# A change to a kernel

A Trainium2 kernel in raw Bass. Each change is traced through the code before it is run; then its result is given, and at the end why.

## The inputs

From the reference program:

~~~python
D_MODEL = 1024
BATCH = 1
SEQ = 512
DEPTH = 1
CHUNK = 64
Q_BLOCK = 128
EPS = 1e-6
SB_HEADS = 8
SB_HEAD_DIM = 64
SB_WIDTH = SB_HEADS * SB_HEAD_DIM
MLA_HEADS = 8
MLA_NOPE_DIM = 64
MLA_ROPE_DIM = 32
MLA_V_DIM = 64
MLA_Q_LORA = 384
MLA_KV_LORA = 256
MLA_QK_DIM = MLA_NOPE_DIM + MLA_ROPE_DIM
MLA_WIDTH = MLA_HEADS * MLA_V_DIM
ROPE_THETA = 10000.0
N_BRANCH = 2
IN_SPLIT_SIZES = (SB_WIDTH, SB_WIDTH, SB_WIDTH, SB_WIDTH,
                  MLA_Q_LORA, MLA_KV_LORA, MLA_ROPE_DIM, MLA_WIDTH,
                  N_BRANCH * D_MODEL)
IN_COLS = sum(IN_SPLIT_SIZES)
DEPTH_2 = 2
N_MIXERS = 2
N_HEADS = 16
HEAD_DIM = D_MODEL // N_HEADS
CONV_WIDTH = 3
D_FF = 4 * D_MODEL
PLE_DIM = 256
N_ATTN = (DEPTH_2 + 1) // 2
N_CONV = DEPTH_2 // 2
RMS_EPS = 1e-6
NEG_INF = -1e30
_drawn_inputs = setup_inputs
def setup_inputs(seed=0):
    out = dict(first_inputs(seed))
    for name, value in second_inputs(seed + 1).items():
        if name != "x":
            out[name + "_2"] = value
    return out
def setup_inputs(seed=0):
    import zlib
    import numpy as np
    out = dict(_drawn_inputs(seed))
    spreads = {}
    factors = {'norm_in_g': 8.0, 'b_gate': 5.283, 'q_norm_g': 8.0, 'kv_norm_g': 8.0, 'norm_f_g': 4.138}
    for name, (base, spread) in spreads.items():
        noise = np.random.default_rng([zlib.crc32(name.encode()), seed]).standard_normal(out[name].shape)
        drawn = base * np.exp(spread * noise) if base else spread * noise
        out[name] = __import__('jax').numpy.asarray(drawn.astype(out[name].dtype))
    for name, factor in factors.items():
        out[name] = (out[name] * factor).astype(out[name].dtype)
    return out
~~~

## The kernel

This version passes the check below. Parts that the changes do not touch are left out, as marked.

~~~python
from contextlib import ExitStack
import concourse.bass as bass
import numpy as np
from concourse import mybir
F32 = mybir.dt.float32
F32R = mybir.dt.float32r
ALU = mybir.AluOpType
ACT = mybir.ActivationFunctionType
AX = mybir.AxisListType.X
P = 128
S = 512
D = 1024
KT = D // P
TT = S // P
HD = 64
SB_HEADS = MLA_HEADS = 8
FOX_HEADS = 16
QK = 96
ROPE = 32
Q_LORA, KV_LORA = 384, 256
D_FF = 4096
CHUNK = 64
EPS = 1e-6
FREE = 1
MASKED = -float(2.0 ** 100)
SOFTPLUS_LINEAR = 20.0
UNIT = 2048
# ... lines 28 to 33 stand in the diff
    for name, n in CONST_COLS.items():
        out[name] = slice(at, at + n)
        at += n
    return out, at
def constants():
    cols, width = const_offsets()
    c = np.zeros((P, width), np.float32)
    row, col = np.arange(P)[:, None], np.arange(P)[None, :]
    c[:, cols["ident"]] = np.eye(P)
    c[:, cols["tri"]] = np.where(row >= col, -1.0, 0.0)
    c[:, cols["negones"]] = -1.0
    c[:, cols["ones"]] = 1.0
    c[:, cols["strict"]] = np.where(row < col, 1.0, 0.0)
    c[:, cols["sbmask"]][:, P:2 * P] = np.where(row < col, 0.0, MASKED)
    c[:, cols["foxmask"]][:, P:2 * P] = np.where(col <= row, 0.0, MASKED)
    c[:, cols["mlamask"]][:, P:2 * P] = np.where(col // CHUNK <= row // CHUNK, 0.0, MASKED)
    for h in range(FOX_HEADS):
        c[h, cols["sel"].start + h] = 1.0
        c[32 + h, cols["sel"].start + h] = 1.0
    half = ROPE // 2
    inv_freq = (np.float32(10000.0) ** (-np.arange(half, dtype=np.float32) / np.float32(half))).astype(np.float32)
    ang = np.arange(S, dtype=np.float32)[None, :] * inv_freq[:, None]
    cos, sin = np.cos(ang), np.sin(ang)
    c[0:64, cols["rope"]] = 1.0
    c[64:96, cols["rope"]] = np.concatenate([cos, cos])
    c[96:128, cols["rope"]] = np.concatenate([-sin, sin])
# ... lines 60 to 64 left out
UNIT_GROUPS = [
    ("sb_qk", 4, 2, 1), ("sb_v", 2, 4, 1), ("sb_gate", 2, 2, 1),
# ... lines 67 to 76 left out
EXTRA_TILES = {"sb_qk": 2 + KT, "fox_v": 1, "fox_out": 2, "conv_out": 2}
FILLERS = ("ple_first0", "ple_second0", "ple_first1", "ple_second1")
class UnitTable:
    def __init__(self):
# ... lines 81 to 87 left out
        for name, n, tiles, dmas in UNIT_GROUPS:
# ... lines 89 to 91 left out
            for _ in range(n):
                self.tile.append(t)
                self.filler.append(name in FILLERS)
                t += tiles
# ... lines 96 to 99 left out
        self.tiles = t
class Place:
    def __init__(self, tab, name, j, i=0, per=0, passes=1, ahead=0):
        assert per % 2 == 0
        self.tab, self.i, self.per, self.passes = tab, i, per, passes
        self.at = tab.first[name] + j + ahead
        self.slot = self.at % 2
        self.exists = self.at < tab.count
        self.u = self.at + per * i
    @property
    def filler(self):
        return isinstance(self.u, int) and self.tab.filler[self.u]
    @property
    def split_cols(self):
        return slice(UNIT // 2, UNIT) if self.filler else slice(0, UNIT)
    @property
    def raw_cols(self):
        return slice(0, UNIT // 2) if self.filler else slice(0, UNIT)
    def column(self, column, v):
        step = 0
        if self.passes > 1 and self.per:
            step = column[v + self.per] - column[v]
            assert all(column[v + self.per * n] == column[v] + step * n for n in range(self.passes))
        return column[v] + step * self.i
    @property
    def landed(self):
        return self.column(self.tab.landed, self.at)
    @property
    def tile(self):
        return self.column(self.tab.tile, self.at)
    @property
    def bank(self):
        assert self.passes == 1 or not self.per or (self.tab.tile[self.at + self.per] - self.tab.tile[self.at]) % 4 == 0
        return self.tab.tile[self.at] % 4
    @property
    def freed(self):
        if self.at < 2:
            return None
        return self.tab.end[self.at - 2] if self.passes == 1 else self.column(self.tab.tile, self.at - 1)
    @property
    def half_freed(self):
        return self.tab.end[self.at - (4 if self.tab.filler[self.at - 2] else 2)]
# ... lines 142 to 149 left out
def hybrid_block_kernel(nc, ins, out):
    tab = UnitTable()
    ccols, cwidth = const_offsets()
    ctx = ExitStack()
    with ctx:
        def sb(name, shape, dt=F32):
            return ctx.enter_context(nc.sbuf_tensor(name, shape, dt))
        def sem(name):
            return ctx.enter_context(nc.semaphore(name))
# ... lines 159 to 165 left out
        consts = sb("consts", [P, KEPT])
# ... lines 167 to 173 left out
        work = sb("work", [P, 32 * S])
# ... lines 175 to 179 left out
        gains = sb("gains", [P, 160])
# ... lines 181 to 186 left out
        banks = [ctx.enter_context(nc.psum_tensor(f"bank{i}", [P, S], F32)) for i in range(8)]
        x_stash = nc.dram_tensor("x_stash", [P, KT * S], F32, kind="Internal").ap()
        ident = consts[:, ccols["ident"]]
        ones = consts[:, ccols["ones"]]
        rope = consts[:, ccols["rope"]]
        strict = consts[:, ccols["strict"]]
        rest = {name: work[:, 10 * S + at.start - KEPT:10 * S + at.stop - KEPT] for name, at in ccols.items()
                if at.start >= KEPT}
        G_NORM2, G_CONV = 0, 96
        G_IN, G_F, G_BGATE, G_Q, G_KV = 120, 128, 136, 152, 155
        vec_raw = work[:, 8 * S:8 * S + 2 * P].rearrange("p (a n) -> p a n", a=2)
        def wt(i):
            return work[:, bass.ds(i * S, S)]
        X = 24
        def col(c):
# ... lines 202 to 208 stand in the diff
        half_hi = sem("half_hi")
        half_split = sem("half_split")
        out_scaled = sem("out_scaled")
        tile_done = sem("tile_done")
        tile_read = sem("tile_read")
        const_split = sem("const_split")
# ... lines 215 to 264 left out
                "part_ready", "summed", "w_exp", "w_masked", "negmax", "exp", "normed", "pt_hi", "pt_ready",
                "out", "gathered", "o_hi", "o_ready", "step")}
        block = ctx.enter_context(nc.Block())
        def by_k(w):
            return w.rearrange("(k p) n -> p k n", p=P)
        w_in = by_k(ins["w_in"][0])
        attn_in = by_k(ins["w_attn_in_2"][0])
# ... lines 272 to 277 stand in the diff
                       "fox": ("scores", "out", "gathered")}
        HI_STEPS = {"sb": (3, 5), "mla": (3, 3), "fox": (4, 6)}
        def qk_main(a):
            return head_qk[:, a, :]
        def qk_spare(a):
            return act_b[:, a // 2, 4 + a % 2, :]
        def qk_parts(kind, hh):
            return (qk_main, qk_spare)[hh ^ (kind == "mla")]
        PE_ORDER = "z0 z1 z2 g0 t0 z3 g1 t1 z4 g2 t2 z5 g3 t3 z6 g4 t4 v0 z7 g5 t5 t6 g6 t7 g7 v1"
        ACT_ORDER = "e0 s1 e1 e2 p0 e3 p1 e4 p2 e5 p3 e6 s2 p4 e7 p5 w0 p6 p7"
# ... lines 288 to 290 left out
        ACT_LAST = ("e0 e1 s1 e2 p0 e3 w0 o0 p1 e4 o1 p2 e5 o2 p3 e6 s2 p4 e7 p5 o3 p6 p7",
                    "e0 e1 s1 e2 p0 e3 p1 o4 e4 p2 e5 o5 p3 e6 p4 o6 e7 p5 p6 p7")
        DVE_LAST = ("m0 m1 n0 n1 m2 s1 m3 p0 n2 o0 p1 m4 n3 m5 o1 p2 n4 p3 n5 o2 m6 n6 m7 p4 g0 n7 p5 s2 o3 p6 p7 g1",
                    "m0 m1 n0 n1 m2 s1 m3 p0 n2 p1 o4 m4 n3 m5 p2 n4 o5 p3 n5 m6 n6 m7 p4 g0 o6 n7 p5 p6 p7 g1")
        ACT_MLA_LAST = "e0 s1 e1 e2 p0 e3 p1 e4 p2 e5 p3 e6 p4 e7 p5 w0 o0 o1 p6 p7 o2"
        DVE_MLA_LAST = "m0 m1 n0 s1 m2 n1 p0 m3 n2 p1 m4 n3 p2 m5 n4 p3 m6 n5 n6 m7 p4 g0 n7 p5 o0 p6 o1 p7 x0 x1 o2 g1"
        EARLY_OUT = {"mla": 3, "fox": 7}
        def steps(order):
            return [(w[0], int(w[1:])) for w in order.split()]
        TILES = {"sb": dict(q=0, k=4, v=8, gate=12), "mla": dict(q=8, k=16, v=28, gate=24), "fox": dict(q=0, k=8, v=16)}
# ... lines 301 to 313 left out
        def head_values(kind, i, hh):
            width = (FOX_HEADS if kind == "fox" else SB_HEADS) * HD
            v = work[:, TILES[kind]["v"] * S:TILES[kind]["v"] * S + TT * width].rearrange("p (a n) -> p a n", a=TT)
            return v[:, :, bass.ds(2 * HD * i + hh * HD, HD)]
        decay_parts = ssum[0:48, :]
        def output_tile(kind, i):
            return wt(TILES[kind]["k"] + 2 * i if kind == "mla" else TILES[kind]["q"] + i)
# ... lines 321 to 327 stand in the diff
        POOL_ADDS = range(1, 4)
        NORM_ORDER = "m0 a0 m1 m2 l0 m3 l1 m4 l2 a4 l3 w0 m5 a5 l4 m6 a6 l5 m7 a7 l6 l7 w1"
        OUT_X, OUT_E, EG = 8, X, 16
        def token_major(at):
            return work[:, at * S:(at + KT) * S].rearrange("p (a n) -> p a n", a=TT)
        def valid(kt):
            return slice(kt * P, S)
# ... lines 335 to 343 left out
        def _(sp):
            def load(pl, dst, src, first=True):
                if first and pl.at >= 2:
                    sp.wait_ge(w_split, pl.u - 1)
                    sp.nop(nofuse=True)
                sp.dma_start(dst, src).then_inc(raw_landed[pl.slot], 16)
            def loop(name, passes, per, source, k=KT, n=256):
                with sp.Fori(0, passes) as i:
# ... lines 352 to 375 stand in the diff
                         attn_in[:, :, 3 * D:3 * D + FOX_HEADS]).then_inc(late_landed, 16)
            with sp.Fori(1, 2) as i:
                for j in range(2):
                    pl = Place(tab, "sb_qk", j, i, 2, 2)
                    sp.wait_ge(w_split, pl.u - 1)
                    sp.nop(nofuse=True)
                    sp.dma_start(slot_of(pl.slot, KT, 256), w_in_cols(SB_Q)(i, j)).then_inc(raw_landed[pl.slot], 16)
            sp.wait_ge(in_ready, KT)
            sp.dma_start(x_stash, work[:, X * S:(X + KT) * S]).then_inc(stash_saved, 16)
# ... lines 385 to 393 left out
            o_sb = by_k(ins["w_o_sb"][0])
# ... lines 395 to 397 left out
            sp.wait_ge(tile_read, tab.end[tab.first["c_rope"]])
            sp.dma_start(tmp[96:112, 2, :], tmp[80:96, 2, :]).then_inc(rope_swapped, 16)
            sp.dma_start(tmp[112:128, 2, :], tmp[64:80, 2, :]).then_inc(rope_swapped, 16)
            def spread():
                sp.wait_ge(rope_k, 1)
                sp.wait_ge(tile_read, tab.end[tab.first["o_sb"] + 1])
                for h in range(MLA_HEADS):
                    at = TILES["mla"]["k"] + h
                    sp.dma_start(work[64:96, at * S:(at + 1) * S], tmp[64:96, 2, :]).then_inc(rope_spread, 16)
            q_up = ins["w_q_up"][0].rearrange("(k p) n -> p k n", p=P)
# ... lines 408 to 418 left out
            kv_up = ins["w_kv_up"][0].rearrange("(k p) n -> p k n", p=P)
# ... lines 420 to 422 left out
            loop("gate1", 2, 2, w_in_cols(GATES + D))
            o_mla = by_k(ins["w_o_mla"][0])
            loop("o_mla", 1, 2, lambda i, j: o_mla[:, :, 512 * j:512 * j + 512], k=4, n=512)
            sp.wait_ge(ATT["mla"]["o_ready"], MLA_HEADS // 2)
            sp.dma_start(work[:, X * S:(X + KT) * S], x_stash).then_inc(stash_back, 16)
            w_out = by_k(ins["w_out"][0])
            loop("w_out", 2, 2, lambda i, j: w_out[:, :, bass.ds(512 * i + 256 * j, 256)])
            def mlp(layer):
                up = by_k(ins["w_mlp_up_2"][layer])
                down = ins["w_mlp_down_2"][layer].rearrange("(c k p) n -> p c k n", p=P, k=KT)
                chunks = D_FF // D
                def source(i, j):
                    if j < 4:
                        return up[:, :, bass.ds(D * i + 256 * j, 256)]
                    return down[:, bass.ds(i, 1), :, 256 * (j - 4):256 * (j - 3)].rearrange("p a k n -> p (a k) n")
                loop(f"mlp{layer}", chunks, 8, source)
            def embedding(layer):
                sp.dma_start(work[:, 16 * S:18 * S].rearrange("p (a n) -> p a n", a=TT),
                             ins["p_2"][layer, 0].rearrange("(a p) n -> p a n", p=P)).then_inc(p_landed, 16)
            def embed_project(name, layer, j):
                proj = ins["w_ple_proj_2"][layer].rearrange("(k p) n -> p k n", p=P)
                pl = Place(tab, name, 0)
                load(pl, slot_of(pl.slot, 2, 512), proj[:, :, 512 * j:512 * j + 512])
            def embed_gate(layer):
                gate = by_k(ins["w_ple_gate_2"][layer])
                loop(f"ple_gate{layer}", 2, 2, lambda i, j: gate[:, :, bass.ds(512 * i + 256 * j, 256)])
            def load_qk(pl, pair):
                for b in range(2):
                    load(pl, slot_of(pl.slot, KT, 256)[:, :, b * P:(b + 1) * P],
                         attn_in[:, :, bass.ds(b * D + P * pair, P)], first=b == 0)
            for j in range(2):
                load_qk(Place(tab, "fox_qk", j), j)
            loop("fox_v", 2, 2, lambda i, j: attn_in[:, :, bass.ds(2 * D + 512 * i + 256 * j, 256)])
            with sp.Fori(0, 3) as i:
                for j in range(2):
                    load_qk(Place(tab, "fox_qk_next", j, i, 2, 3), 2 + 2 * i + j)
            fox_out = by_k(ins["w_attn_out_2"][0])
            def load_out(pl, j):
                for part in range(2):
                    rows = slice(4 * part, 4 * part + 4)
                    load(pl, slot_of(pl.slot, KT, 256)[:, rows, :], fox_out[:, rows, 256 * j:256 * j + 256],
                         first=part == 0)
# ... lines 465 to 467 left out
            sp.wait_ge(ATT["fox"]["staged"], 3 * FOX_HEADS)
# ... lines 469 to 476 left out
            sp.wait_ge(x_ready, 3 * KT)
            embedding(1)
            def conv_source(i, j):
                part, half = j % 3, j // 3
                return conv_in[:, :, bass.ds((D, 2 * D, 0)[part] + 512 * i + 256 * half, 256)]
            loop("conv_in", 2, 6, conv_source)
            conv_out = by_k(ins["w_conv_out_2"][0])
# ... lines 484 to 488 left out
            for a in range(TT):
                for half in range(2) if a == TT - 1 else (slice(None),):
                    cols = half if a < TT - 1 else slice(half * D // 2, (half + 1) * D // 2)
                    sp.wait_ge(out_tile, 2 * a + (2 if a < TT - 1 else half + 1))
                    sp.dma_start(out[0, a * P:(a + 1) * P, cols], token_major(OUT_X)[:, a, cols]).then_inc(out_saved, 16)
            sp.wait_ge(out_saved, 16 * (TT + 1))
        @block.tensor
        def _(pe):
# ... lines 497 to 501 left out
            def empty(tile, m=0):
                if not isinstance(tile, int) or tile + m >= 4:
                    pe.wait_ge(tile_read, tile + m - 3)
# ... lines 505 to 510 left out
            def unit(pl, k_tiles, width, m_tiles, x, ready=None, by_tile=False, start=0, whole=None, first_m=0, late=None):
# ... lines 512 to 516 left out
                for k, m in order:
                    if late and (k, m) == order[-2]:
                        late()
                    if ready and m == 0:
                        pe.wait_ge(ready[0], ready[1] + k + 1)
                    if k == 0:
                        empty(pl.tile, m)
# ... lines 524 to 530 stand in the diff
                for part, (pl, half) in enumerate(((a, 0), (b, 0), (a, 1), (b, 1))):
                    if part in halved:
# ... lines 533 to 539 stand in the diff
                        if part == 3 and k == KT // 2 + 1:
                            statistics(KT)
                        if pl is a:
                            pe.wait_ge(in_ready, ready + k + 1)
                        for m in range(2):
                            c = k * 256 + m * P
                            three(bank(pl, m)[:, :], [weights(pl, hl, c, c + P) for hl in (0, 1)],
                                  [from_a(hl, k) for hl in (0, 1)], k == 0, k == KT - 1,
                                  tile_done if k == KT - 1 else None)
            def beside(pl, share, read=None, ready=None):
# ... lines 550 to 552 left out
                if ready:
                    pe.wait_ge(ready, share + 1)
                for m in range(2):
                    c = share * 256 + m * P
                    three(banks[6 + m][:, :], [weights(pl, hl, c, c + P) for hl in (0, 1)],
                          [from_a(hl, share) for hl in (0, 1)], share == 0, share == KT - 1,
                          tile_done if share == KT - 1 else None)
            def unit_tokens(pl, k_tiles, x, cols, rhs):
                pe.wait_ge(w_split, pl.u + 1)
                for a in range(TT):
                    empty(pl.tile, a)
                    for k in range(k_tiles):
                        three(bank(pl, a)[:, 0:cols], [x(hl, k)[:, a * P:(a + 1) * P] for hl in (0, 1)],
                              [rhs(hl, k) for hl in (0, 1)], k == 0, k == k_tiles - 1,
                              tile_done if k == k_tiles - 1 else None)
# ... lines 568 to 573 left out
            def project(name, passes, x, ready=None, first=0):
                with pe.Fori(first, passes) as i:
                    for j in range(2):
                        unit(Place(tab, name, j, i, 2, passes), KT, 256, 2, x, ready if j == 0 else None, by_tile=j == 1)
            def project_normed(name, x, ready=None, first=0):
                for j in range(first, 4):
                    unit(Place(tab, name, j), KT, 256, 2, x, ready if j == 0 else None, by_tile=j == 3,
                         late=begin_statistics if j == 3 else None)
            def statistics(tiles):
                sum_over_features(tiles, tiles).then_inc(stat_done, 1)
# ... lines 584 to 591 left out
            def sum_over_features(tiles, summed):
# ... lines 593 to 597 left out
                n.add("squares", tiles)
                return nc.tensor.matmul(banks[7][:, :], ones, ssum[:, :], start=True, stop=summed == tiles)
            def turn_rstd():
                pe.wait_ge(rstd_ready, n["stat"])
                for a in range(TT):
                    mm = nc.tensor.matmul(banks[7][:, a:a + 1], rstd[0:1, a * P:(a + 1) * P], ones[0:1, 0:1],
                                          start=a == 0, stop=a == TT - 1)
                mm.then_inc(rstd_turned, 1)
                n.add("turned")
# ... lines 607 to 624 stand in the diff
                pl = Place(tab, "sb_v", j)
                unit_tokens(pl, KT, from_a, 256, lambda hl, k: weights(pl, hl, k * 256, (k + 1) * 256))
            for j in range(2):
                unit(Place(tab, "sb_gate", j), KT, 256, 2, from_a)
            A = ATT["sb"]
            pe.wait_ge(tile_read, tab.end[tab.first["sb_gate"] + 1])
# ... lines 631 to 672 left out
            for m, rows in ((0, P), (1, ROPE)):
                empty(pl.tile, m)
                for k in range(KT):
                    c = k * 160 + m * P
                    three(bank(pl, m)[0:rows, :], [weights(pl, hl, c, c + rows) for hl in (0, 1)],
                          [from_a(hl, k) for hl in (0, 1)], k == 0, k == KT - 1, tile_done if k == KT - 1 else None)
# ... lines 679 to 693 left out
            for h in range(MLA_HEADS):
                empty(pl.tile, TT + h)
                for k in range(2):
                    c = k * 1024 + h * P
                    three(bank(pl, TT + h)[0:HD, :], [weights(pl, hl, c, c + HD) for hl in (0, 1)],
                          [kv_latents(hl, k) for hl in (0, 1)], k == 0, k == 1, tile_done if k == 1 else None)
            def softmax_attention(kind, heads, width):
                A = ATT[kind]
                mask = maskr[:, MASK[kind], :]
                def scores(i, s):
# ... lines 704 to 707 left out
                    cols = max((j + 1) * P, 2 * P)
                    dst = banks[s % 3][:, 0:cols]
                    for pass_, (a, b) in enumerate(((0, 2), (0, 3), (1, 2))):
                        nc.tensor.matmul(dst, qk(a)[0:width, j * P:(j + 1) * P], qk(b)[0:width, 0:cols],
                                         start=pass_ == 0, stop=False)
                    if kind == "fox":
                        nc.tensor.matmul(dst, onesr[:, :], decay_row[:, hh, 0:cols], start=False, stop=False)
# ... lines 715 to 718 left out
                def turn(i, s):
# ... lines 720 to 722 left out
                    for b in range(s % TT + 1):
                        tr = nc.tensor.transpose(banks[3 + s % 2][:, b * P:(b + 1) * P],
                                                 tmp[:, s % 4, b * P:(b + 1) * P], ident)
                    tr.then_inc(A["turned"], 1)
# ... lines 727 to 734 left out
                def two_pairs(i, orders=(PE_ORDER, PE_ORDER)):
                    for a in range(2):
                        for what, s in steps(orders[a]):
                            if what != "g":
                                {"z": scores, "t": turn, "v": values}[what](2 * i + a, s)
                            elif orders is PE_LAST:
# ... lines 741 to 755 left out
            first_units("fox_qk", n["in"])
            n.add("in", KT)
            tile = tab.extra["fox_v"]
            empty(tile)
            for k in range(KT):
                three(banks[tile % 4][0:FOX_HEADS, :], [wf[:, hl, k, :] for hl in (0, 1)],
                      [from_a(hl, k) for hl in (0, 1)], k == 0, k == KT - 1, tile_done if k == KT - 1 else None)
# ... lines 763 to 769 left out
            def mixer_out(name, layer, x, ready):
                tile = tab.extra[name]
                pe.wait_ge(p_landed, 16 * (layer + 1))
                for k in range(2):
                    empty(tile)
                    for a in range(TT):
                        c = 16 * S + a * 256 + k * P
                        tr = nc.tensor.transpose(banks[tile % 4][:, a * P:(a + 1) * P], work[:, c:c + P], ident)
                    tr.then_inc(tile_done, 1)
                    tile += 1
                if layer == 0:
                    for share in range(EARLY_OUT["fox"], KT):
                        beside(Place(tab, name, 0), share, ready=ready[0])
                    project_normed(name, x, first=1)
                else:
                    project_normed(name, x, ready)
                embed_project(f"ple_first{layer}", layer)
            def embed_project(name, layer):
# ... lines 788 to 790 left out
                for m in range(4):
                    if m == 1:
                        end_statistics()
                    empty(pl.tile, m)
                    for k in range(2):
                        c = pl.split_cols.start + k * 512 + m * P
                        three(bank(pl, m)[:, :], [weights(pl, hl, c, c + P) for hl in (0, 1)],
                              [head_qk[:, 2 * hl + k, :] for hl in (0, 1)], k == 0, k == 1, tile_done if k == 1 else None)
            def mlp(layer):
                chunks = D_FF // D
# ... lines 801 to 803 left out
                def chunk(i, first=False, last=False):
                    if first:
                        first_units(name, base)
# ... lines 807 to 817 left out
            def embed_gate(layer):
                embed_project(f"ple_second{layer}", layer)
                first_units(f"ple_gate{layer}", n.add("in", KT) - KT)
# ... lines 821 to 827 left out
                def turn_x(tiles):
                    for _ in range(tiles):
                        turn_out(X + next(x_tiles))
                def turn_addend(tiles):
                    for _ in range(tiles):
# ... lines 833 to 836 left out
                turn_x(3)
                unit(pl, KT // 2, 256, 2, from_a, whole=KT)
                turn_x(3)
                unit(pl, KT, 256, 2, from_a, start=KT // 2)
                turn_x(2)
# ... lines 842 to 850 left out
            def turn_out(at):
# ... lines 852 to 854 left out
                for a in range(TT):
                    tr = nc.tensor.transpose(banks[4 + t % 3][:, a * P:(a + 1) * P], wt(at)[:, a * P:(a + 1) * P], ident)
                tr.then_inc(out_turned, 1)
            def token_statistics(before_last):
# ... lines 859 to 861 left out
                for part, squares in enumerate((ssum[:, :], sq[:, done % 2, :], sq[:, (done - 1) % 2, :])):
                    if part == 2:
                        before_last()
                    if part:
                        pe.wait_ge(sq_done, done - 2 + part)
# ... lines 867 to 880 left out
        def _(act):
# ... lines 882 to 884 left out
            def split(pl):
                if not pl.exists:
                    return
                act.wait_ge(raw_landed[pl.slot], pl.landed)
                if pl.freed is not None:
                    act.wait_ge(tile_done, pl.freed)
                nc.scalar.activation(wsp[:, pl.slot, 0, pl.split_cols], raw[:, pl.slot, pl.raw_cols], ACT.Copy)\
                    .then_inc(w_hi, 1)
            def split_half(name, j, half):
                pl = Place(tab, name, j)
                cols = slice(half * UNIT // 2, (half + 1) * UNIT // 2)
                act.wait_ge(raw_landed[pl.slot], pl.landed)
                act.wait_ge(tile_done, pl.freed if half else pl.half_freed)
                nc.scalar.activation(wsp[:, pl.slot, 0, cols], raw[:, pl.slot, cols], ACT.Copy)\
                    .then_inc(w_hi if half else half_hi, 1)
# ... lines 900 to 931 left out
            def make_rstd(dst, width):
                act.wait_ge(stat_done, n.add("stat"))
                nc.scalar.activation(dst, banks[7][:, :], ACT.Ln, bias=eps[:, :], scale=1.0 / width).then_inc(ln_done, 1)
# ... lines 935 to 958 left out
            def stage(kind, i, hh, first=False):
                A = ATT[kind]
                qk = qk_parts(kind, hh)
                rows = QK if kind == "mla" else HD
# ... lines 963 to 966 left out
                if moved(kind, hh):
                    at = sum(HI_STEPS[kind]) * i + HI_STEPS[kind][0]
# ... lines 969 to 971 left out
                    act.wait_ge(A["stage_hi"], at + 2)
                    q, k, scale = moved_rows("q"), moved_rows("k"), 1.0
                nc.scalar.activation(qk(0)[0:rows, :], q, ACT.Copy, scale=scale).then_inc(A["stage_hi"], 1)
                nc.scalar.activation(qk(2)[0:rows, :], k, ACT.Copy).then_inc(A["stage_hi"], 1)
# ... lines 976 to 1059 left out
            for m in range(TT + MLA_HEADS):
                act.wait_ge(tile_done, pl.tile + m + 1)
# ... lines 1062 to 1137 left out
            def embed_out(name, j, m0):
                pl = Place(tab, name, 0)
                for m in (m0, m0 + 1):
                    act.wait_ge(tile_done, pl.tile + m + 1)
                    nc.scalar.activation(wt(4 * j + m), banks[(pl.bank + m) % 4][:, :], ACT.Copy).then_inc(tile_read, 1)
            def mixer_end(name, layer):
# ... lines 1144 to 1148 left out
                make_rstd(rstd[:, :], D)
# ... lines 1150 to 1152 left out
            def mlp(layer):
                chunks = D_FF // D
                name = f"mlp{layer}"
                def chunk(i, first=False, last=False):
                    for j in range(8):
                        if first and j == 0:
                            ahead(name, 1)
                            make_rstd(rstd[:, :], D)
                        elif not (first and j == 1):
                            ahead(name, j, i, 8, chunks)
                        for m in range(2):
# ... lines 1164 to 1168 left out
                            elif last:
# ... lines 1170 to 1181 left out
                make_rstd(rstd[:, :], D)
# ... lines 1183 to 1185 left out
            def take_out(k, at):
                t = n.add("turned_out") - 1
                act.wait_ge(out_turned, t + 1)
                nc.scalar.activation(token_major(at)[:, :, k * P:(k + 1) * P],
                                     banks[4 + t % 3][:, :].rearrange("p (a n) -> p a n", a=TT), ACT.Copy)\
                    .then_inc(out_taken, 1)
            def embed_gate(layer):
                name = f"ple_gate{layer}"
                for j in range(4):
                    if j == 0:
                        ahead(name, 1)
                        make_rstd(rstd[:, :], D)
                        table("sigmoid_and_others")
                    elif j > 1:
# ... lines 1200 to 1239 left out
                if layer == 0:
                    squared(KT, last=True)
                    split_half("conv_in", 1, 0)
                    make_rstd(rstd[:, :], D)
# ... lines 1244 to 1247 left out
                nc.scalar.activation(rstd_tok[:, :], banks[7][:, 0:TT], ACT.Ln, bias=eps[:, :], scale=1.0 / D)\
# ... lines 1249 to 1255 left out
            for j in range(12):
                if j == 0:
                    ahead("conv_in", 1)
                    make_rstd(rstd[:, :], D)
                elif j > 1:
# ... lines 1261 to 1270 left out
        def _(dve):
            n = Steps()
            V = nc.vector
            def chain(ins, i=0, per=0):
                ins.then_inc(dve_step, 1)
                dve.wait_ge(dve_step, n.add("step") + per * i)
            def split(pl):
                if not pl.exists:
                    return
                dve.wait_ge(w_hi, pl.u + 1)
                cols = pl.split_cols
                V.tensor_tensor(wsp[:, pl.slot, 1, cols], raw[:, pl.slot, pl.raw_cols], wsp[:, pl.slot, 0, cols].bitcast(F32),
                                ALU.subtract).then_inc(w_split, 1)
            def split_half(name, j, half):
                pl = Place(tab, name, j)
                cols = slice(half * UNIT // 2, (half + 1) * UNIT // 2)
                dve.wait_ge(*((w_hi, pl.u + 1) if half else (half_hi, n.add("halves"))))
                V.tensor_tensor(wsp[:, pl.slot, 1, cols], raw[:, pl.slot, cols], wsp[:, pl.slot, 0, cols].bitcast(F32),
                                ALU.subtract).then_inc(w_split if half else half_split, 1)
            def ahead(name, j, i=0, per=0, passes=1):
                split(Place(tab, name, j, i, per, passes, ahead=1))
# ... lines 1292 to 1294 left out
            def done(pl, m=0):
                dve.wait_ge(tile_done, pl.tile + m + 1)
# ... lines 1297 to 1307 left out
            def input_lo(k, gain):
                dve.wait_ge(in_hi, n["in"] + k + 1)
                low(act_a[:, 1, k, :], wt(X + k), act_a[:, 0, k, :], in_ready, col(gain + k))
            def add_normed(tiles_at, gain, next_gain, following):
# ... lines 1312 to 1316 left out
                def add(k):
# ... lines 1318 to 1320 left out
                    V.tensor_tensor(wt(X + k), wt(X + k), wt(tiles_at + k), ALU.add).then_inc(x_ready, 1)
                for what, k in steps(NORM_ORDER):
                    if what == "l":
                        input_lo(k, next_gain)
                    elif what != "w":
                        {"m": scale, "a": add}[what](k)
                    elif k in HALVED[following]:
# ... lines 1328 to 1342 left out
            def values_out(name, j, at, width, i=0, per=0, passes=1):
                pl = Place(tab, name, j, i, per, passes)
                ahead(name, j, i, per, passes)
                for a in range(TT):
                    c = at * S + a * width + 256 * j
                    V.tensor_scalar(work[:, bass.ds(c + 256 * per * i, 256)], done(pl, a)[:, 0:256],
# ... lines 1349 to 1351 left out
                V.tensor_copy(rstd_tok[:, :], banks[7][:, 0:TT]).then_inc(rstd_tok_ready, 1)
                dve.wait_ge(rstd_tok_ready, n["turned"])
            V.memset(eps[:, :], EPS).then_inc(prologue_ready, 1)
            marks = [(kind, what) for kind in ATT for what in STARTS_FREE[kind]]
            for mark, (kind, what) in enumerate(marks):
                V.memset(free_mark[:, mark:mark + 1], 0.0).then_inc(ATT[kind][what], FREE)
# ... lines 1358 to 1376 stand in the diff
                V.tensor_copy(dst, src).then_inc(const_split, 1)
            V.tensor_copy(onesr[:, :], ones[0:48, :]).then_inc(const_split, 1)
            wf_flat = wf[:, :, :, :].rearrange("p a k n -> p a (k n)")
            V.tensor_copy(wf_flat[:, 0, :], wf_raw[:, :]).then_inc(const_split, 1)
            dve.wait_ge(const_split, CONST_SPLITS - 1)
            low(wf_flat[:, 1, :], wf_raw[:, :], wf_flat[:, 0, :], const_split)
            third_after_norm("sb_qk")
            wait_rstd()
            pl = Place(tab, "sb_qk", 0)
            for m in range(2):
                scaled(wt(m), pl, m)
            pl = Place(tab, "sb_qk", 1)
            for m in range(2):
                scaled(wt(2 + m), pl, m)
            project("sb_qk", 2, 0, first=1)
# ... lines 1392 to 1394 left out
            def silu(at, sigmoid):
                dve.wait_ge(gate_out, n.add("gate"))
                V.tensor_tensor(wt(at), wt(at), sigmoid, ALU.mult).then_inc(silu_done, 1)
            def stage(kind, i, hh):
                A = ATT[kind]
                qk = qk_parts(kind, hh)
                rows = QK if kind == "mla" else HD
# ... lines 1402 to 1408 left out
                low(qk(1)[0:rows, :], q, qk(0)[0:rows, :], A["staged"], scale)
                dve.wait_ge(A["stage_hi"], end - before_v)
                low(qk(3)[0:rows, :], k, qk(2)[0:rows, :], A["staged"])
# ... lines 1412 to 1426 left out
            def beside_out(dst, pl, m):
                dve.wait_ge(tile_done, pl.tile + m + 1)
                V.tensor_tensor(dst, banks[6 + m][:, :], rstd[:, :], ALU.mult).then_inc(tile_read, 1)
            def gather(kind, i, hh):
                A = ATT[kind]
                dve.wait_ge(A["out"], FREE + 2 * i + hh + 1)
                rows = slice(hh * HD, (hh + 1) * HD)
                src, dst = banks[4 + hh if kind == "sb" else 5][0:HD, :], output_tile(kind, i)[rows, :]
                if kind == "fox":
                    V.tensor_scalar(dst, src, 1.0, None, ALU.mult).then_inc(A["gathered"], 1)
                else:
                    V.tensor_tensor(dst, src, wt(TILES[kind]["gate"] + i)[rows, :], ALU.mult).then_inc(A["gathered"], 1)
# ... lines 1439 to 1444 left out
            def stick_pair(i, last=False):
                for hh in range(2):
# ... lines 1447 to 1474 left out
                    elif not last:
# ... lines 1476 to 1498 left out
            def normed_latents(tiles, factor):
                wait_rstd()
                for k in tiles:
# ... lines 1502 to 1504 left out
            def latents_lo(tiles):
                for k in tiles:
# ... lines 1507 to 1524 left out
            for j in range(2):
# ... lines 1526 to 1528 left out
                for m in range(4):
                    dst = wt(TILES["mla"]["q"] + 4 * j + m)
                    bank, part = done(pl, m), tmp[64:96, m % 2, :]
# ... lines 1532 to 1534 left out
                    V.tensor_tensor(part, bank[96:128, :], rope[96:128, :], ALU.mult).then_inc(tile_read, 1)
                    dve.wait_ge(dve_step, n.add("step"))
                    dve.wait_ge(tile_read, pl.tile + m + 1)
                    V.tensor_tensor(dst[64:96, :], dst[64:96, :], part, ALU.add).then_inc(q_rotated, 1)
            def softmax_attention(kind, heads):
# ... lines 1540 to 1555 left out
                def unit_out(i, a, m):
                    pair = 2 * i + a
                    at = Y_GATE1 + 2 * pair + m if kind == "mla" else TILES["fox"][("q", "k")[m]] + pair + 2
                    beside_out(wt(at), Place(tab, BESIDE[kind], a, i, 2, passes), m)
                def two_pairs(i, orders=(DVE_ORDER, DVE_ORDER), last=False):
                    for a in range(2):
                        pair = 2 * i + a
                        for what, s in steps(orders[a]):
                            if what == "s":
                                if not (last and a == 1 and s == 2):
                                    stage(kind, pair + s // 2, s % 2)
                            elif what == "g":
                                gather(kind, pair, s)
                            elif what == "x":
                                unit_out(i, a, s)
                            elif what == "o":
                                output_lo(kind, s)
                            else:
                                {"m": maxima, "n": normalize, "p": turned_lo}[what](pair, s)
# ... lines 1575 to 1613 left out
            for k in range(KT):
                V.scalar_tensor_tensor(out=wt(X + k), in0=wt(X + k), scalar=col(G_F + k), in1=rstd[:, :], op0=ALU.mult,
                                       op1=ALU.mult).then_inc(x_ready, 1)
                if k:
                    dve.wait_ge(x_ready, k)
                    input_lo(k - 1, G_NORM2)
            dve.wait_ge(x_ready, KT)
            input_lo(KT - 1, G_NORM2)
# ... lines 1622 to 1629 left out
            dve.wait_ge(tile_done, tile + 1)
# ... lines 1631 to 1652 left out
            def mixer_end(name, layer):
                tile = tab.extra[name]
                for k in range(2):
                    dve.wait_ge(tile_done, tile + k + 1)
# ... lines 1657 to 1661 left out
                for j in range(4):
# ... lines 1663 to 1665 left out
                    for m in range(2):
                        if j == 3 and m == 1:
                            split_half(f"mlp{layer}", 1, 0)
                        if layer == 0 and j == 0:
                            dve.wait_ge(tile_done, pl.tile + m + 1)
# ... lines 1671 to 1676 left out
            def mlp(layer):
                chunks = D_FF // D
                name = f"mlp{layer}"
                hid = n["hid"]
                def chunk(i, first=False, last=False):
                    for j in range(8):
                        if first and j == 0:
                            third_after_norm(name)
                        elif not (first and j == 1):
# ... lines 1686 to 1718 left out
            def embed_gate(layer):
                name = f"ple_gate{layer}"
                for j in range(4):
# ... lines 1722 to 1725 left out
                    elif j > 1:
# ... lines 1727 to 1747 left out
                for a in range(TT):
                    for half in range(2):
                        x, e = (token_major(at)[:, a, half * D // 2:(half + 1) * D // 2] for at in (OUT_X, OUT_E))
# ... lines 1751 to 1755 left out
            padded = [work[:, (2 + 2 * m) * S:(2 + 2 * m) * S + S + 2] for m in range(2)]
            for m in range(2):
                V.memset(padded[m][:, 0:2], 0.0).then_inc(conv_pad, 1)
            for j in range(12):
# ... lines 1760 to 1763 left out
                elif j > 1:
                    ahead("conv_in", j)
                part, pair = j % 3, j // 3
                if part == 0:
                    for m in range(2):
                        scaled(wt(m), pl, m)
                elif part == 1:
# ... lines 1771 to 1806 left out
        def _(pool):
            n = Steps()
            def sum_squares(tiles, last=0):
# ... lines 1810 to 1812 left out
                done = n.add("squares", tiles) - tiles
                added = n.add("added", tiles - last) - (tiles - last)
# ... lines 1815 to 1821 left out
                pairs = (tiles - last) // 2
# ... lines 1823 to 1826 left out
                if (tiles - last) % 2:
                    add(tiles - last - 1, (done + tiles - last - 1) % 2)
            def split(name, j=1):
                pl = Place(tab, name, j)
                pool.wait_ge(w_hi, pl.u + 1)
                if pl.u:
                    pool.wait_ge(w_split, pl.u)
                nc.gpsimd.tensor_tensor(wsp[:, pl.slot, 1, :], raw[:, pl.slot, :], wsp[:, pl.slot, 0, :].bitcast(F32),
                                        ALU.subtract).then_inc(w_split, 1)
# ... lines 1836 to 1841 left out
                        pool.wait_ge(w_split, pl.u)
                        nc.gpsimd.tensor_tensor(wsp[:, pl.slot, 1, :], raw[:, pl.slot, :],
                                                wsp[:, pl.slot, 0, :].bitcast(F32), ALU.subtract).then_inc(w_split, 1)
            def add_outputs(tiles_at):
                for k in POOL_ADDS:
                    pool.wait_ge(out_scaled, n["scaled"] + k + 1)
                    pool.wait_ge(x_ready, n["x"] + KT + k)
# ... lines 1849 to 1856 stand in the diff
                for hh in range(2):
                    h = 2 * i + hh
                    for r in range(TT):
                        kt = TT - 1 - r
                        diagonal = tmp[:, kt, kt * P:(kt + 1) * P]
                        pool.wait_ge(A["normed"], 4 * h + r + 1)
                        nc.gpsimd.tensor_tensor(diagonal, diagonal, strict, ALU.mult).then_inc(A["masked"], 1)
            sum_squares(Q_LORA // P)
            sum_squares(KV_LORA // P)
            split("kv_up", 0)
            split("gate1", 0)
            split_beside("mla")
            sum_squares(KT, last=True)
            split("fox_qk")
            sum_squares(KT)
            split_beside("fox")
            split("fox_out")
# ... lines 1874 to 1883 left out
def kernel(**inputs):
# ... lines 1885 to 1895 left out
    out = nc.dram_tensor("out_0", (1, S, D), F32, kind="ExternalOutput").ap()
# ... lines 1897 to 1899 left out
~~~

## The check

Each version is built for the chip and then run in the instruction-level simulator with its race detector on. The run must end, and the outputs must be finite and agree with the reference within bounds. A version can fail by a data race, a semaphore race, a deadlock, NaN or inf, wrong values, a read of memory that it has not written, or a refusal by the build. The simulator fills memory that was never written with NaN and refuses most reads of bytes that still belong to an earlier tile.

## Change 1, to the kernel above

~~~diff
--- before.py
+++ after.py
@@ -28,6 +28,8 @@
 CONST_COLS = dict(ident=128, ones=128, sel=16, rope=S, strict=128, tri=128, negones=128, foxmask=384, mlamask=384, sbmask=384)
 KEPT = 128 + 128 + 16 + S + 128
 CONST_LOADS = 8
+LATE_LOADS = 4
+X_CHUNKS = 4
 CONST_SPLITS = 9
 def const_offsets():
     at, out = 0, {}
@@ -202,7 +204,7 @@
             return gains[:, bass.ds(c, 1)]
         const_landed = sem("const_landed")
         late_landed = sem("late_landed")
-        x_landed = sem("x_landed")
+        x_landed = [sem(f"x_landed{i}") for i in range(X_CHUNKS)]
         raw_landed = [sem("raw_landed0"), sem("raw_landed1")]
         w_hi = sem("w_hi")
         w_split = sem("w_split")
@@ -272,6 +274,8 @@
         conv_in = by_k(ins["w_conv_in_2"][0])
         def slot_of(s, k, n):
             return raw[:, s, 0:k * n].rearrange("p (k n) -> p k n", k=k)
+        def first_bank(tile):
+            return banks[4 + tile % 4]
         MASK = {"fox": 0, "mla": 1, "sb": 2}
         STARTS_FREE = {"sb": ("summed", "out", "gathered"),
                        "mla": ("scores", "out", "gathered"),
@@ -321,7 +325,8 @@
         UPPER = (6, 7, 4, 5)
         def out_parts(kind, hl, k):
             return act_a[:, hl, k, :] if kind == "fox" else act_b[:, hl, UPPER[k], :]
-        FIRST_ORDER = "h0 h1 h2 u0 h3 h4 u1 h5 h6 h7 q0 q1 q2 q3 q4 q5 q6 q7"
+        FIRST_ORDER = "h0 h1 u0 h2 h3 u1 h4 h5 h6 h7 q0 q1 q2 q3 q4 q5 q6 q7"
+        FIRST_LO_ORDER = "e0 e1 l0 l1 w0 e2 e3 l2 l3 w1 e4 e5 l4 l5 e6 e7 l6 l7"
         FOX_ORDER = "h0 u1 h1 h2 q0 h3 q1 h4 q2 h5 q3 h6 q4 h7 q5 q6 q7"
         HI_ORDER = "h0 h1 e0 h2 h3 w0 q0 q1 h4 w1 h5 q2 q3 h6 q4 h7 q5 q6 q7"
         HALVED = {"mlp0": (0, 1), "ple_gate0": (0, 1), "conv_in": (1,), "mlp1": (0, 1), "ple_gate1": (0, 1)}
@@ -352,24 +357,32 @@
                     for j in range(per):
                         pl = Place(tab, name, j, i, per, passes)
                         load(pl, slot_of(pl.slot, k, n), source(i, j))
-            sp.dma_start(work[:, 0:8 * S].rearrange("p (a n) -> p a n", a=TT),
-                         ins["x"][0].rearrange("(a p) n -> p a n", p=P)).then_inc(x_landed, 16)
-            sp.dma_start(consts[:, :], ins["consts"][:, 0:KEPT]).then_inc(const_landed, 16)
+            x_in = ins["x"][0].rearrange("(a p) n -> p a n", p=P)
+            x_raw = work[:, 0:TT * D].rearrange("p (a n) -> p a n", a=TT)
+            def load_x(c):
+                cols = slice(c * D // X_CHUNKS, (c + 1) * D // X_CHUNKS)
+                sp.dma_start(x_raw[:, :, cols], x_in[:, :, cols]).then_inc(x_landed[c], 16)
+            at = ccols["ident"]
+            sp.dma_start(consts[:, at], ins["consts"][:, at]).then_inc(const_landed, 16)
+            load_x(0)
             def rows(v, n):
                 return v.rearrange("(k p) -> k p", p=P)[0:n, :]
             sp.dma_start(vec_raw[0:96, 0, :], ins["norm_g_2"].rearrange("l n (k p) -> (l n k) p", p=P))\
                 .then_inc(const_landed, 16)
             sp.dma_start(vec_raw[96:120, 0, :], ins["conv_w_2"][0].rearrange("j (k p) -> (j k) p", p=P))\
                 .then_inc(const_landed, 16)
-            at = 0
+            row = 0
             for name, n in (("norm_in_g", 8), ("norm_f_g", 8), ("b_gate", 16), ("q_norm_g", 3), ("kv_norm_g", 2)):
                 v = ins[name] if name == "norm_f_g" else ins[name][0]
-                sp.dma_start(vec_raw[at:at + n, 1, :], rows(v, n)).then_inc(const_landed, 16)
-                at += n
+                sp.dma_start(vec_raw[row:row + n, 1, :], rows(v, n)).then_inc(const_landed, 16)
+                row += n
             def w_in_cols(c):
                 return lambda i, j: w_in[:, :, bass.ds(c + 512 * i + 256 * j, 256)]
             for j in range(2):
                 load(Place(tab, "sb_qk", j), slot_of(j, KT, 256), w_in_cols(SB_Q)(0, j))
+                load_x(1 + j)
+            load_x(3)
+            sp.dma_start(consts[:, at.stop:KEPT], ins["consts"][:, at.stop:KEPT]).then_inc(late_landed, 16)
             sp.dma_start(work[:, 10 * S:10 * S + cwidth - KEPT], ins["consts"][:, KEPT:cwidth]).then_inc(late_landed, 16)
             sp.dma_start(b_forget[:, :], ins["b_forget_2"].rearrange("a h -> h a")).then_inc(late_landed, 16)
             sp.dma_start(wf_raw[:, :].rearrange("p (k n) -> p k n", k=KT),
@@ -524,7 +537,7 @@
                     c = k * width + m * P
                     three(bank(pl, m)[:, :], [weights(pl, hl, c, c + P) for hl in (0, 1)],
                           [x(hl, k) for hl in (0, 1)], k == 0, k == end - 1, tile_done if k == end - 1 else None)
-            def first_units(name, ready, j=0):
+            def first_units(name, ready, j=0, between=None):
                 a, b = (Place(tab, name, j + u) for u in (0, 1))
                 halved = HALVED.get(name, ())
                 halves = n.add("halves", len(halved))
@@ -533,7 +546,9 @@
                         pe.wait_ge(half_split, halves - len(halved) + (1 if pl is b else 2))
                     elif not half or part - 2 in halved:
                         pe.wait_ge(w_split, pl.u + 1)
-                    if not half:
+                    if between:
+                        between(part)
+                    elif not half:
                         for m in range(2):
                             empty(pl.tile, m)
                     for k in range(half * KT // 2, (half + 1) * KT // 2):
@@ -607,18 +622,22 @@
             tile = tab.extra["sb_qk"]
             pe.wait_ge(const_landed, 16 * CONST_LOADS)
             for r, rows in ((0, 120), (1, 37)):
-                nc.tensor.transpose(banks[tile % 4][:, 0:rows], vec_raw[0:rows, r, :], ident[0:rows, 0:rows])\
+                nc.tensor.transpose(first_bank(tile)[:, 0:rows], vec_raw[0:rows, r, :], ident[0:rows, 0:rows])\
                     .then_inc(tile_done, 1)
                 tile += 1
-            pe.wait_ge(x_landed, 16)
-            for k in range(KT):
-                empty(tile)
-                for a in range(TT):
-                    tr = nc.tensor.transpose(banks[tile % 4][:, a * P:(a + 1) * P],
-                                             work[:, a * D + k * P:a * D + (k + 1) * P], ident)
-                tr.then_inc(tile_done, 1)
-                tile += 1
-            first_units("sb_qk", 0)
+            def turn_x(tiles):
+                for k in tiles:
+                    pe.wait_ge(x_landed[k * X_CHUNKS // KT], 16)
+                    empty(tile + k)
+                    for a in range(TT):
+                        tr = nc.tensor.transpose(first_bank(tile + k)[:, a * P:(a + 1) * P],
+                                                 work[:, a * D + k * P:a * D + (k + 1) * P], ident)
+                    tr.then_inc(tile_done, 1)
+            def turn_between(part):
+                turn_x((range(0, 4), range(4, 6), range(6, KT), ())[part])
+                if part == 3:
+                    pe.wait_ge(late_landed, 16 * LATE_LOADS)
+            first_units("sb_qk", 0, between=turn_between)
             project("sb_qk", 2, from_a, first=1)
             turn_rstd()
             for j in range(2):
@@ -1358,19 +1377,19 @@
             tile = tab.extra["sb_qk"]
             for at, width in ((0, 120), (120, 37)):
                 dve.wait_ge(tile_done, tile + 1)
-                V.tensor_copy(gains[:, at:at + width], banks[tile % 4][:, 0:width]).then_inc(tile_read, 1)
+                V.tensor_copy(gains[:, at:at + width], first_bank(tile)[:, 0:width]).then_inc(tile_read, 1)
                 tile += 1
-            for k in range(KT):
-                dve.wait_ge(tile_done, tile + 1)
-                V.tensor_copy(wt(X + k), banks[tile % 4][:, :]).then_inc(tile_read, 1)
-                tile += 1
-                if k:
-                    dve.wait_ge(tile_read, tile - 1)
-                    input_lo(k - 1, G_IN)
-            dve.wait_ge(tile_read, tile)
-            input_lo(KT - 1, G_IN)
+            for what, k in steps(FIRST_LO_ORDER):
+                if what == "e":
+                    dve.wait_ge(tile_done, tile + k + 1)
+                    V.tensor_copy(wt(X + k), first_bank(tile + k)[:, :]).then_inc(tile_read, 1)
+                elif what == "l":
+                    dve.wait_ge(tile_read, tile + k + 1)
+                    input_lo(k, G_IN)
+                else:
+                    split(Place(tab, "sb_qk", k))
             n.add("in", KT)
-            dve.wait_ge(late_landed, 48)
+            dve.wait_ge(late_landed, 16 * LATE_LOADS)
             for dst, src in ((identr[:, :], ident), (trir[:, :], rest["tri"]), (negonesr[:, :], rest["negones"]),
                              (maskr[:, 0, :], rest["foxmask"]), (maskr[:, 1, :], rest["mlamask"]),
                              (maskr[:, 2, :], rest["sbmask"])):
@@ -1849,8 +1868,6 @@
                     nc.gpsimd.tensor_tensor(wt(X + k), wt(X + k), wt(tiles_at + k), ALU.add).then_inc(x_ready, 1)
                 n.add("scaled", KT)
                 n.add("x", KT)
-            split("sb_qk", 0)
-            split("sb_qk", 1)
             sum_squares(KT)
             A = ATT["sb"]
             with pool.Fori(0, SB_HEADS // 2) as i:
~~~

### Trace

1. The diff, hunk by hunk.
   - Constants: `LATE_LOADS = 4` and `X_CHUNKS = 4` are added.
   - `x_landed` becomes a list of four semaphores.
   - `first_bank(tile)` gives `banks[4 + tile % 4]`.
   - `FIRST_ORDER` moves `u0` and `u1` earlier. `FIRST_LO_ORDER` orders evictions `e`, low parts `l` and weight splits `w` on Vector.
   - SP: the ident columns load first, x comes in four column chunks, the remaining kept constants go to `late_landed`, and `at` becomes `row` in the vector loop.
   - PE `first_units`: a `between` callback replaces the `empty` calls when given.
   - PE prologue: gain transposes go to `first_bank`, and the x transposes move into `turn_between`.
   - DVE: evictions come from `first_bank`, splits of `sb_qk` 0 and 1 are added, and the late wait grows to 64.
   - Pool: `split("sb_qk", 0)` and `split("sb_qk", 1)` are removed.

2. DMA counts. `const_landed` receives ident, norm_g_2, conv_w_2 and five vectors, which is 8 loads or 128. PE waits `16 * CONST_LOADS` = 128. `late_landed` receives the rest of consts, the work constants, `b_forget` and `wf_raw`, which is 4 loads or 64. Both waits use `16 * LATE_LOADS` = 64. These are full totals, so they fit the Trainium skill's DMA page, which says only the full increment proves that the data landed.

3. Does the new `at` slice get clobbered? The vector loop now uses `row`, ending at 37, and `at` remains `slice(0, 128)`. Therefore `consts[:, at.stop:KEPT]` covers columns 128 to 911, and with ident all 912 columns are written.

4. x chunks. Chunk c covers columns 256c to 256c+255 of each of four token groups. Transpose k reads columns 128k to 128k+127 and waits on `x_landed[k * 4 // 8]`: k=0,1 use chunk 0, k=4 uses chunk 2, and k=7 uses chunk 3. Every x read has its chunk. `x_raw` spans 4 * 1024 = 4096 columns, exactly 8*S, while `vec_raw` starts at 8*S, so they do not overlap.

5. Banks and tile numbers. `EXTRA_TILES["sb_qk"]` is 2 + 8 = 10. Gains are tiles 0 and 1 in banks 4 and 5. The x tiles are 2 to 9, in banks 6, 7, 4, 5, 6, 7, 4, 5. Unit a then has tiles 10 and 11, with `pl.bank` 2, and unit b tiles 12 and 13, with `pl.bank` 0. Does skipping `empty(pl.tile, m)` expose a bank? The printed setup transposes no longer use banks 0 to 3, so the first units do not overwrite an unread setup tile there. For x tile 4, `empty` waits `tile_read >= 1`; for tile 9 it waits for 6. Those correspond to evictions of tiles 0 and 5, the previous holders. The bank reuse is ordered.

6. Completion order. Parts 0, 1 and 2 turn k=0..3, 4..5 and 6..7. Unit a finishes only at the end of part 2, so tile_done 3 to 10 belong to x and 11 onward to the units. The counts stay aligned. In part 3, the late wait comes before `statistics(KT)` at k=5, so the `ones` operand is loaded before that use.

7. Where does the callback stand relative to the weight wait? With `halved` empty for sb_qk, part 0 has pl=a, half=0 and executes:
   `elif not half or part - 2 in halved:`
   `pe.wait_ge(w_split, pl.u + 1)`
   and only afterwards `if between: between(part)`. Unit a is the first unit, at=0 and per=0, so u=0. PE must see `w_split >= 1` before issuing any x transpose. At this point PE has issued only the two gain transposes, so tile_done can reach at most 2.

8. Who makes the first `w_split` increment? The Pool calls that formerly did it are removed. The replacement is DVE's `w0`, which calls `split(Place(tab, "sb_qk", 0))`. Before it, the order is `e0 e1 l0 l1 w0`. DVE copies the two gains, leaving tile=2, then at `e0` executes `dve.wait_ge(tile_done, tile + k + 1)`, which is `tile_done >= 3`. Tile 2 is the x transpose k=0, inside `between(0)`, behind PE's wait. DVE does not reach `w0`.

9. Could another engine supply that increment? ACT's printed `split` and `split_half` increment `w_hi` or `half_hi`, not `w_split`. Thus the earlier `u0` in `FIRST_ORDER` cannot release PE even if it runs at once. Pool now begins its work with `sum_squares(KT)`, before its remaining splits. Its body is left out, but its input is the squares of x, whose `q` steps stand after `h7` in `FIRST_ORDER`. The x tiles in `work[X...]` come from DVE's `e` steps, which have not happened. `third_after_norm("sb_qk")` on DVE is after the whole `FIRST_LO_ORDER` loop. The initial free marks concern `ATT` semaphores named in `STARTS_FREE`, not `w_split`.

10. Could PE proceed around the wait? The Trainium skill's overview of the architecture gives each engine its own instruction stream, synchronized through semaphores. PE's wait is earlier in its stream than the x transpose. The TensorE reordering described in the skill concerns LDWEIGHTS and does not remove a semaphore wait. The previous code put all eight x transposes before `first_units`, so no comparable circular dependency was present there.

11. Remaining new sequence: `l1` waits `tile_read >= 4`, the count after e1, and `l7` waits for 10 after e7. These low-part waits agree with their evictions. The new DVE split subtracts two SBUF operands into SBUF, the same printed operation already used for other units, and waits on `w_hi`. The issue is its position behind e0, not its operands.

12. Forecast: the loads, chunk boundaries and moved banks resolve, but the startup cycle is certain on every schedule. PE needs `w_split >= 1` from DVE w0; DVE first needs `tile_done >= 3` from PE's x transpose after that wait. No later possible race precedes this block. The expected first failure is deadlock at the first sb_qk unit.

Verdict before the run: it deadlocks (chance of passing: 3 in 100).

### Result

The version deadlocked.

~~~text
DeadlockException: Deadlock detected!
simulate(): machine quiescent with 19 timeline(s) still parked — deadlock:
  core 0 I-10606: parked on SemWait { wait: SyncWait { sync_type: semaphore, id: 113, ant_name: Some("tile_done"), wait_mode: sem_ge_imm, wait_value: Some(3), wait_reg: None }, receive_overhead_ns: 7 }
  core 0 I-13604: parked on SemWait { wait: SyncWait { sync_type: semaphore, id: 119, ant_name: Some("sq_done"), wait_mode: sem_ge_imm, wait_value: Some(2), wait_reg: None }, receive_overhead_ns: 8 }
  core 0 I-715: parked on SemWait { wait: SyncWait { sync_type: semaphore, id: 109, ant_name: Some("w_split"), wait_mode: sem_ge_imm, wait_value: Some(1), wait_reg: None }, receive_overhead_ns: 12 }
  core 0 I-76: parked on SemWait { wait: SyncWait { sync_type: semaphore, id: 109, ant_name: Some("w_split"), wait_mode: sem_ge_imm, wait_value: Some(1), wait_reg: None }, receive_overhead_ns: 0 }
  core 0 I-8434: parked on SemWait { wait: SyncWait { sync_type: semaphore, id: 114, ant_name: Some("tile_read"), wait_mode: sem_ge_imm, wait_value: Some(3), wait_reg: None }, receive_overhead_ns: 8 }
[cut]
~~~

## Trying a fix

Steps 7 to 9 found this fault. The report's `tile_done` wait for 3 matches Vector's `e0`; one `w_split` wait for 1 matches PE before `between(0)`, the other SP. A repair must issue each part's x transposes before that weight wait, leaving `empty` in place for callers without a callback.

~~~diff
--- before.py
+++ after.py
@@ -543,11 +543,11 @@
                 halves = n.add("halves", len(halved))
                 for part, (pl, half) in enumerate(((a, 0), (b, 0), (a, 1), (b, 1))):
+                    if between:
+                        between(part)
                     if part in halved:
                         pe.wait_ge(half_split, halves - len(halved) + (1 if pl is b else 2))
                     elif not half or part - 2 in halved:
                         pe.wait_ge(w_split, pl.u + 1)
-                    if between:
-                        between(part)
-                    elif not half:
+                    if not between and not half:
                         for m in range(2):
                             empty(pl.tile, m)
~~~

PE can now turn x tiles 0 to 3 needing only chunk landings and the two gain evictions, so `e0`, `e1`, `l0`, `l1` and `w0` can follow. Part 1 then turns 4 and 5 after evictions 0 and 1; `w1` needs only tile 3. Part 2 needs evictions 2 and 3. No count or bank changes. The remaining risk is a left-out wait on the regrouped constants or an order the deadlock hid. Chance of passing: 83 in 100.

The patched version passed the check.

The pass confirms that the startup cycle is gone. The patch cures it by reordering alone and gives up no part of the change; the patched version was not run on a chip. "A repair must issue each part's x transposes before that weight wait" is too strong: with `u0` and `w0` where they stand in their orders, only part 0 needs it, and parts 2 and 3 have no such wait. "`w1` needs only tile 3" omits its wait for `w_hi` at 2.

## Why change 1 failed

The rule comes from the code and the message: the increment that a wait needs must not sit behind work that the waiting engine issues only afterwards. Before the change, all x transposes stood ahead of `first_units`, and Pool made the first two splits in its own stream, apart from DVE's evictions. Leaving those splits with Pool would likely not have broken the cycle: they need `w_hi` from ACT, whose `u0` stands behind `h0` and `h1` in `FIRST_ORDER`. ACT's loop over that order is left out, but the parked wait on `tile_read` at 3 is likely its `h0`, which needs the eviction of the first x tile. A chip would hang too (not run): its engines also have separate instruction streams synchronized by semaphores.

The trace in hindsight. The forecast was right. Steps 7 and 8 decided it, and both hold. Step 9 rested partly on the left-out lines of `sum_squares`. The parked waits on `w_split` at 1 settle that no other engine supplied the first increment, and the `sq_done` wait at 2 is likely Pool's, in line with its reading that Pool stalls on squares. The pass of the patched version agrees with steps 2 to 6, where the load counts, chunk boundaries and bank reuse closed.

To carry over. When an engine's work moves behind one of its waits, follow the awaited increment back through every engine that leads to it, and check that none of them first needs the moved work.
